# A change to a kernel

A Trainium2 kernel in raw Bass. Each change is traced through the code before it is run; then its result is given, and at the end why.

## The inputs

From the reference program:

~~~python
D_MODEL = 1024
BATCH = 1
SEQ = 1024
DEPTH = 1
D_PLE = 256
CONV_WIDTH = 4
NORM_EPS = 1e-6
RG_WIDTH = D_MODEL // 2
RG_BLOCKS = 8
RG_BLOCK = RG_WIDTH // RG_BLOCKS
RG_C = 8.0
GDN_HEADS = 8
GDN_DK = 128
GDN_DV = 128
GDN_KEY = GDN_HEADS * GDN_DK
GDN_VAL = GDN_HEADS * GDN_DV
GDN_CHUNK = 64
S5_WIDTH = D_MODEL // 2
S5_GROUP = 16
S5_GROUPS = S5_WIDTH // S5_GROUP
S5_STATE = 64
D_MIX = RG_WIDTH + GDN_VAL + S5_WIDTH
N_IN = 2 * RG_WIDTH + 2 * GDN_KEY + 2 * GDN_VAL + 2 * GDN_HEADS + 2 * S5_WIDTH
_first_inputs = first_inputs
_narrow_inputs = first_inputs
DEPTH_2 = 2
GRID_W = 64
CTX_LEN = 256
EPS = 1e-6
LSTM_HEADS = 4
LSTM_DIM = 128
LSTM_WIDTH = LSTM_HEADS * LSTM_DIM
LSTM_CONV = 5
LSTM_CHUNK = 128
ATTN_HEADS = 8
ATTN_KV_HEADS = 2
ATTN_GROUP = ATTN_HEADS // ATTN_KV_HEADS
ATTN_DIM = 64
ATTN_WINDOW = 128
ATTN_BLOCK = 128
ROPE_BASE = 10000.0
AB_IN = sum(AB_SPLITS)
AB_OFFSETS = tuple(sum(AB_SPLITS[:i + 1]) for i in range(len(AB_SPLITS) - 1))
def setup_inputs(seed=0):
    out = dict(first_inputs(seed))
    for name, value in second_inputs(seed + 1).items():
        if name != "x":
            out[name + "_2"] = value
    return out
def setup_inputs(seed=0):
    import zlib
    import numpy as np
    out = dict(_drawn_inputs(seed))
    spreads = {}
    factors = {'norm_mix_g_2': 4.158,
     'norm_ffn_g_2': 3.122,
     'ab_conv_w_2': 7.857,
     'ab_head_g_2': 8.0,
     'gm_ln_g_2': 3.088,
     'gm_ln_b_2': 3.931,
     'gm_b_s_2': 3.008}
    for name, (base, spread) in spreads.items():
        noise = np.random.default_rng([zlib.crc32(name.encode()), seed]).standard_normal(out[name].shape)
        drawn = base * np.exp(spread * noise) if base else spread * noise
        out[name] = jnp.asarray(drawn.astype(out[name].dtype))
    for name, factor in factors.items():
        out[name] = (out[name] * factor).astype(out[name].dtype)
    return out
~~~

## The kernel

This version passes the check below. Parts that the changes do not touch are left out, as marked.

~~~python
from contextlib import ExitStack
import numpy as np
import concourse.bass as bass
from concourse import mybir
F32 = mybir.dt.float32
I32 = mybir.dt.int32
U32 = mybir.dt.uint32
ALU = mybir.AluOpType
ACT = mybir.ActivationFunctionType
AX = mybir.AxisListType
P = 128
SEQ = 1024
D = 1024
NT = SEQ // P
KD = D // P
BANK = 512
# ... lines 17 to 23 left out
        self.eng, self.sem, self.n, self.off = eng, sem, 0, 0
# ... lines 25 to 42 left out
        self.nc, self.name, self.ctx, self.sems = nc, name, ExitStack(), []
    def sb(self, name, shape, dt=F32):
        return self.ctx.enter_context(self.nc.sbuf_tensor(f"{self.name}_{name}", shape, dt))
    def sem(self, name):
        self.sems.append(self.nc.alloc_semaphore(f"{self.name}_{name}"))
        return self.sems[-1]
# ... lines 49 to 63 left out
        block = st.block()
# ... lines 65 to 78 left out
        def _(eng):
            with nc.allow_non_contiguous_dma(reason="one value per channel"):
                for i, name in enumerate(("norm_g", "ple_norm_g")):
                    eng.dma_start(C.gain[:, i, :], A[name][0].rearrange("(k p) -> p k", p=P)).then_inc(s_g, 16)
            eng.wait_ge(s_g, 32)
def stage_norm(nc, C, name, X, XT, gain, shift, nt=NT, src=None, rows_out=None, keep=None):
# ... lines 85 to 92 left out
        s_tr, s_evv, s_eva = st.sem("turned"), st.sem("evac_v"), st.sem("evac_a")
        s_rows = [st.sem("rows0"), st.sem("rows1")]
        block = st.block()
        @block.sync
        def _(eng):
            if src is not None:
                for t in range(nt):
                    eng.dma_start(X[:, t, :], src[t * P:(t + 1) * P, :]).then_inc(s_load[t], 16)
            if rows_out is not None:
                for t in range(nt):
                    eng.wait_ge(s_xn, t + 1)
                    eng.dma_start(rows_out[t * P:(t + 1) * P, :], xn[:, t % 2, :]).then_inc(s_rows[t % 2], 16)
                for q in range(2):
                    eng.wait_ge(s_rows[q], 16 * (nt // 2))
        @block.scalar
        def _(eng):
            def root(t):
                if src is not None:
                    eng.wait_ge(s_load[t], 16)
                eng.activation(junk[:, :], X[:, t, :], ACT.Square, accum_out=ssq[:, t:t + 1]).then_inc(s_ssq, 1)
                eng.wait_ge(s_ssq, t + 1)
                eng.activation(rms[:, t:t + 1], ssq[:, t:t + 1], ACT.Sqrt, bias=C.eps[:, 0:1], scale=1.0 / D).then_inc(s_rms, 1)
# ... lines 115 to 167 left out
    dst = ([("rgx", i) for i in range(4)] + [("rgg", i) for i in range(4)] + [("q", i) for i in range(8)]
           + [("k", i) for i in range(8)] + [("v", i) for i in range(8)] + [("z", i) for i in range(8)]
           + [("u", i) for i in range(4)] + [("s5g", i) for i in range(4)])
# ... lines 171 to 179 left out
        sq = st.sb("sq", [P, SEQ])
# ... lines 181 to 187 left out
        s_cv, s_cvd, s_out, s_sq, s_ss, s_nr, s_st = (st.sem(x) for x in ("cv", "cvchain", "out", "sq", "ss", "nr", "st"))
        s_sil = st.sem("sil")
        s_nd = st.sem("nd")
        block = st.block()
# ... lines 192 to 259 left out
            def root(n):
                eng.wait_ge(s_ss, lidx[n] + 1)
                if lidx[n]:
                    eng.wait_ge(s_nd, lidx[n])
                for half in range(2):
                    ins = eng.activation(nrm[:, half * 512:(half + 1) * 512], C.ps[6 + half][:, :], ACT.Sqrt, bias=C.eps[:, 0:1])
                ins.then_inc(s_nr, 1)
# ... lines 267 to 343 left out
def stage_softplus(nc, C, name, x, out, n, w, negate=False):
    with Stage(nc, name) as st:
        ab, e, u, ln, r = (st.sb(s, [n, w]) for s in ("abs", "e", "u", "ln", "r"))
        s_e, s_u, s_ln, s_a, s_v = (st.sem(s) for s in ("e", "u", "ln", "act", "dve"))
        block = st.block()
        @block.scalar
        def _(eng):
            step = Steps(eng, s_a)
            step(eng.activation(ab[:, :], x, ACT.Abs))
            eng.activation(e[:, :], ab[:, :], ACT.Exp, scale=-1.0).then_inc(s_e, 1)
            eng.wait_ge(s_u, 1)
            eng.activation(ln[:, :], u[:, :], ACT.Ln).then_inc(s_ln, 1)
# ... lines 356 to 374 left out
        par = ctx.enter_context(nc.sbuf_tensor("gdn_par", [8, 4], F32))
# ... lines 376 to 378 left out
            s_p, s_v = st.sem("par"), st.sem("dve")
            block = st.block()
            @block.sync
            def _(eng):
                with nc.allow_non_contiguous_dma(reason="one value per head"):
                    eng.dma_start(par[:, 0:1], A["gdn_a_log"].rearrange("a h -> h a")).then_inc(s_p, 16)
                    eng.dma_start(par[:, 1:2], A["gdn_dt_bias"].rearrange("a h -> h a")).then_inc(s_p, 16)
            @block.vector
            def _(eng):
                eng.wait_ge(s_p, 32)
                eng.tensor_scalar(xa[:, :], S.ab[:, 1, :], par[:, 1:2], None, ALU.add).then_inc(s_v, 1)
# ... lines 390 to 394 left out
            cols = st.sb("cols", [P, NT, 4, HEADS])
# ... lines 396 to 400 left out
            def _(eng):
                eng.activation(ea, par[:, 0:1], ACT.Exp).then_inc(s_ea, 1)
                eng.activation(R[:, 1, :], S.ab[:, 0, :], ACT.Sigmoid).then_inc(s_be, 1)
                eng.wait_ge(s_G, 1)
                eng.activation(R[:, 2, :], R[:, 0, :], ACT.Exp).then_inc(s_eG, 1)
                eng.wait_ge(s_d, 1)
                eng.activation(R[:, 4, :], g[:, :], ACT.Exp).then_inc(s_dec, 1)
# ... lines 408 to 425 left out
            def _(eng):
                eng.wait_ge(s_neg, 1)
                eng.wait_ge(s_dec, 1)
                for n in range(NT):
                    for i, q in enumerate((0, 1, 3, 4)):
                        c = (n * 4 + i) * HEADS
                        ins = eng.transpose(C.ps[0][:, c:c + HEADS], R[:, q, n * P:(n + 1) * P], C.ident[0:8, 0:8])
                ins.then_inc(s_col, 1)
            @block.sync
            def _(eng):
                eng.wait_ge(s_neg, 1)
                eng.dma_start(S.d["grow"], R[:, 0:3, :]).then_inc(s_st, 16)
                eng.wait_ge(s_cc, 1)
                eng.dma_start(S.d["gcol"], cols[:, :, :, :].rearrange("p n q h -> p n (q h)")).then_inc(s_st, 16)
                eng.wait_ge(s_st, 32)
def stage_gdn(nc, C, A, S, MIX, X):
    GH = 4
    LV = 7
    with Stage(nc, "gdn") as st:
        g2 = range(2)
        def two(name, shape):
            return [st.sb(f"{name}{g}", shape) for g in g2]
# ... lines 448 to 451 left out
        bcs = [two("bc", [P, 3, GH, P]), spare[2:4]]
        cols = [two(f"col{par}", [P, 4, HEADS]) for par in range(2)]
# ... lines 454 to 458 left out
        def sems(name):
            return [st.sem(f"{name}{g}") for g in g2]
# ... lines 461 to 465 left out
        s_lm, s_lw, s_z, s_c = st.sem("lmask"), st.sem("lmaskw"), st.sem("zero"), st.sem("chain")
        block = st.block()
        names = ("k", "q", "v")
        def f(t):
            return t[:, :, :].rearrange("p h c -> p (h c)")
# ... lines 471 to 696 left out
        sq = st.sb("sq", [P, 2, SEQ])
        z = st.sb("z", [P, 2, SEQ])
        rt = st.sb("rt", [P, 2, SEQ])
        gn = st.sb("gn", [P, 1])
        s_g, s_sq, s_ss, s_rt, s_v, s_f = (st.sem(x) for x in ("gain", "sq", "ss", "rt", "dve", "final"))
        s_zz = [st.sem("z0"), st.sem("z1")]
        md = Modulation(st, C, A, S, room_of(X), mod, cond, first, count)
        block = st.block()
# ... lines 705 to 717 left out
            def root(h):
                for half in range(2):
                    eng.wait_ge(s_ss, 2 * h + half + 1)
                    if h >= 2:
                        eng.wait_ge(s_f, h - 1)
                    eng.activation(rt[:, h % 2, half * 512:(half + 1) * 512], C.ps[2 * (h % 2) + half][:, :], ACT.Sqrt,
                                   bias=C.eps[:, 0:1], scale=1.0 / P).then_inc(s_rt, 1)
# ... lines 725 to 768 left out
            def _(eng):
                with nc.allow_non_contiguous_dma(reason="one value per channel"):
                    eng.dma_start(lam[:, :], A["rg_lambda"][0].rearrange("(t p) -> p t", p=P)).then_inc(s_l, 16)
                eng.wait_ge(s_l, 16)
# ... lines 773 to 775 left out
            bias = st.sb("bias", [P, 2, RT])
# ... lines 777 to 779 left out
            gate = st.sb("gate", [P, RT, SEQ])
# ... lines 781 to 874 left out
        mult = st.sb("mult", [P, P])
# ... lines 876 to 886 left out
        Pm, Ps, M = st.sb("Pm", [P, GB, P]), st.sb("Ps", [P, GB, P]), st.sb("M", [P, GB, L, CG])
# ... lines 888 to 896 left out
        s_par, s_bc, s_c, s_u, s_io, s_v, s_a = (st.sem(s) for s in ("par", "b", "c", "u", "iota", "dve", "act"))
        s_dt, s_pi, s_pw, s_ct, s_prep = (st.sem(s) for s in ("dt", "powersin", "powers", "cturned", "prepared"))
        s_fr, s_cs, s_F, s_Q, s_T, s_H, s_Mt, s_Mc, s_B, s_Vp, s_vr, s_C, s_Y, s_D, s_st = (st.sem(s) for s in (
            "frame", "cossin", "F", "Q", "tables", "Hcopied", "Mturned", "Mcopied", "tablecopies", "Vps", "Vread", "states",
            "yps", "ycopied", "store"))
        s_pt, s_c2, s_sc = (st.sem(s) for s in ("parturned", "cond", "silu"))
        block = st.block()
# ... lines 904 to 1215 left out
        gate = st.sb("gate", [P, ST_, SEQ])
        w = st.sb("w", [P, ST_, S5_W])
        par = st.sb("par", [P, 2, ST_])
        s_y = [st.sem(f"y{t}") for t in range(ST_)]
        s_par, s_w, s_x, s_g, s_z, s_v, s_mm, s_sig, s_f, s_yd = (st.sem(x) for x in ("par", "w", "x", "gate", "z", "dve", "mm", "sig", "final", "yd"))
# ... lines 1221 to 1223 left out
        block = st.block()
        @block.gpsimd
        def _(eng):
            step = Steps(eng, s_gn)
            eng.wait_ge(s_ng, 32)
            norm_gains(eng, step, mod, gains, ng, one, 0)
# ... lines 1230 to 1272 left out
        def _(eng):
            eng.wait_ge(s_w, 16)
            eng.wait_ge(s_z, ST_)
            for t in range(ST_):
                for half in range(2):
                    for k in range(ST_):
                        ins = eng.matmul(C.ps[(2 * t + half) % 8][:, :], w[:, k, t * P:(t + 1) * P],
                                         z[:, k, half * 512:(half + 1) * 512], start=(k == 0), stop=(k == ST_ - 1))
                    ins.then_inc(s_mm, 1)
# ... lines 1282 to 1284 left out
def stage_gemm(nc, C, name, srcs, H, mode, gain_row=None):
# ... lines 1286 to 1293 left out
        s_sg, s_v, s_ev, s_g = st.sem("sig"), st.sem("dve"), st.sem("evac"), st.sem("gain")
        block = st.block()
# ... lines 1296 to 1322 left out
        def _(eng):
            if mode == "gate":
                for u in range(NC_ * NT):
                    eng.wait_ge(s_mm[0], u + 1)
                    if u >= 2:
                        eng.wait_ge(s_ev, u - 1)
                    eng.activation(tmp[:, u % 2, :], C.ps[(u % 4) * ns][:, :], ACT.Sigmoid).then_inc(s_sg, 1)
# ... lines 1330 to 1352 left out
def stage_rms_rows(nc, C, name, X, gain_row, dst=None):
# ... lines 1354 to 1357 left out
        s_g, s_ssq, s_rms, s_v, s_x, s_st = (st.sem(x) for x in ("gain", "ssq", "rms", "dve", "x", "store"))
        block = st.block()
        @block.sync
        def _(eng):
            eng.dma_start(gr[:, :], gain_row.partition_broadcast(P)).then_inc(s_g, 16)
            if dst is not None:
                for t in range(NT):
                    eng.wait_ge(s_x, t + 1)
                    eng.dma_start(dst[t * P:(t + 1) * P, :], X[:, t, :]).then_inc(s_st, 16)
                eng.wait_ge(s_st, 16 * NT)
        @block.scalar
        def _(eng):
            for t in range(NT):
                eng.activation(junk[:, :], X[:, t, :], ACT.Square, accum_out=ssq[:, t:t + 1]).then_inc(s_ssq, 1)
                eng.wait_ge(s_ssq, t + 1)
                eng.activation(rms[:, t:t + 1], ssq[:, t:t + 1], ACT.Sqrt, bias=C.eps[:, 0:1], scale=1.0 / D).then_inc(s_rms, 1)
        @block.vector
        def _(eng):
            step = Steps(eng, s_v)
            eng.wait_ge(s_g, 16)
            for t in range(NT):
                eng.wait_ge(s_rms, t + 1)
                step(eng.reciprocal(rstd[:, t:t + 1], rms[:, t:t + 1]))
                eng.scalar_tensor_tensor(X[:, t, :], X[:, t, :], rstd[:, t:t + 1], gr[:, :], ALU.mult, ALU.mult).then_inc(s_x, 1)
# ... lines 1382 to 1385 left out
        s_l, s_t, s_c = st.sem("load"), st.sem("turned"), st.sem("copied")
        block = st.block()
        @block.sync
        def _(eng):
            eng.dma_start(pr[:, :, :], A["p"][0, 0].rearrange("(t p) c -> p t c", p=P)).then_inc(s_l, 16)
        @block.tensor
        def _(eng):
            eng.wait_ge(s_l, 16)
            for k in range(KP):
                for half in range(2):
                    for t in range(4):
                        ins = eng.transpose(C.ps[2 * k + half][:, t * P:(t + 1) * P], pr[:, 4 * half + t, k * P:(k + 1) * P], C.ident[:, :])
                    ins.then_inc(s_t, 1)
        @block.vector
        def _(eng):
            for k in range(KP):
                for half in range(2):
                    eng.wait_ge(s_t, 2 * k + half + 1)
                    eng.tensor_copy(pT[:, k, half * BANK:(half + 1) * BANK], C.ps[2 * k + half][:, :]).then_inc(s_c, 1)
class Modulation:
    def __init__(self, st, C, A, S, room, mod, sc, first, count):
        self.C, self.A, self.S, self.mod, self.sc, self.first, self.count = C, A, S, mod, sc, first, count
        wx = room.rearrange("p (b k c) -> p b k c", b=2, k=KD)
        self.w = (wx[:, 0], wx[:, 1])
        self.row, self.brow = st.sb("modrow", [2, 2, BANK]), st.sb("modbias", [count, BANK])
# ... lines 1411 to 1422 left out
        C = self.C
# ... lines 1424 to 1469 left out
def stage_route(nc, C, name, HT, w_router, idx, gate, modulation=None):
    E, CAP = w_router.shape[1], 2 * SEQ // w_router.shape[1]
# ... lines 1472 to 1480 left out
        s_w, s_mm, s_d, s_e, s_v, s_aff, s_t, s_top, s_t2 = (st.sem(x) for x in ("w", "mm", "dif", "exp", "dve", "aff", "turned", "top", "turned2"))
# ... lines 1482 to 1487 left out
        block = st.block()
        @block.gpsimd
        def _(eng):
            if modulation:
                eng.wait_ge(s_ng, 32)
                eng.wait_ge(md.s_done, 1)
                norm_gains(eng, Steps(eng, s_gn), mod, gains, ng, one, layer)
        @block.sync
        def _(eng):
            with nc.allow_non_contiguous_dma(reason="short rows"):
                eng.dma_start(wr[:, :, :], w_router.rearrange("(k p) e -> p k e", p=P)).then_inc(s_w, 16)
                if modulation:
                    md.bias(eng)
                    md.load(eng, 0)
                    md.load(eng, 1)
                    eng.dma_start(ng[:, 0, :], A["norm_mix_g_2"][layer].rearrange("(k p) -> p k", p=P)).then_inc(s_ng, 16)
                    eng.dma_start(ng[:, 1, :], A["norm_ffn_g_2"][layer].rearrange("(k p) -> p k", p=P)).then_inc(s_ng, 16)
# ... lines 1505 to 1523 left out
        def _(eng):
            eng.wait_ge(s_d, 1)
            eng.activation(aff[:, :, :], aff[:, :, :], ACT.Exp).then_inc(s_e, 1)
            if modulation:
                md.rows(eng, range(count))
                md.finish(eng)
# ... lines 1530 to 1553 left out
def stage_moe(nc, C, name, X, xrows, yacc, idx, gate, gain, shift, wg, wu, wd, gt_row):
    E = wg.shape[0]
    HB = BANK
    TURNS = E // 2
    with Stage(nc, name) as st:
        two = range(2)
# ... lines 1560 to 1569 left out
        s_xv, s_xa, s_g, s_u, s_si, s_h, s_ht, s_hv, s_ha, s_y, s_y0, s_y1, s_z, s_v = (st.sem(x) for x in (
# ... lines 1571 to 1574 left out
        block = st.block()
# ... lines 1576 to 1669 left out
        def _(eng):
            def evac_x(i, q):
                eng.wait_ge(s_xt[q], i + 1)
                for k in range(4, KD):
                    ins = eng.activation(xT[:, k, :], C.ps[1][:, (k - 4) * P:(k - 3) * P], ACT.Identity,
                                         bias=shift[:, k:k + 1], scale=gain[:, k:k + 1])
# ... lines 1676 to 1741 left out
def stage_gmlp_v(nc, C, A, HT, V):
    NCV = GM_H // BANK
    with Stage(nc, "gmv") as st:
# ... lines 1745 to 1749 left out
        s_mm, s_gl, s_bn, s_ag, s_sd, s_v, s_o = (st.sem(x) for x in ("mm", "gelu", "bn", "aggr", "sd", "dve", "out"))
        block = st.block()
        @block.sync
        def _(eng):
            for c in range(NCV):
                if c >= 2:
                    eng.wait_ge(s_mm, NT * (c - 1))
                eng.dma_start(w[:, c % 2, :, :], A["gm_w_in_2"][0][:, GM_H + c * BANK:GM_H + (c + 1) * BANK]
                              .rearrange("(k p) c -> p k c", p=P)).then_inc(s_w[c % 2], 16)
# ... lines 1759 to 1770 left out
        def _(eng):
            for u in range(NCV * NT):
                c, t = u // NT, u % NT
                eng.wait_ge(s_mm, u + 1)
                eng.activation(V[:, t, c * BANK:(c + 1) * BANK], C.ps[u % 8][:, :], ACT.Gelu_apprx_tanh).then_inc(s_gl, 1)
            eng.wait_ge(s_ag, NT)
            eng.activation(sd[:, :], ag[:, :, 1], ACT.Sqrt, bias=C.eps[:, 0:1]).then_inc(s_sd, 1)
# ... lines 1778 to 1791 left out
def stage_gmlp_u(nc, C, name, A, HT, V, UT, part, parts):
# ... lines 1793 to 1795 left out
    with Stage(nc, name) as st:
# ... lines 1797 to 1807 left out
        s_p, s_wt, s_wc, s_uu, s_ug, s_ex, s_ec, s_m, s_v, s_o = (st.sem(x) for x in (
            "par", "wsturned", "wscopied", "ups", "ugelu", "exps", "excopied", "mixed", "dve", "out"))
        block = st.block()
# ... lines 1811 to 1858 left out
        def _(eng):
            for t in range(NU):
                for half in range(2):
                    eng.wait_ge(s_uu, 2 * t + half + 1)
                    eng.activation(UT[:, t, half * BANK:(half + 1) * BANK], C.ps[2 * (t % 2) + half][:, :], ACT.Gelu_apprx_tanh).then_inc(s_ug, 1)
# ... lines 1864 to 1883 left out
ML_H, CTX = 4, 256
ALL = CTX + SEQ
NA_ = ALL // P
AT_D = 64
def stage_ab_proj(nc, C, A, HA, S):
    w_in = A["ab_w_in_2"][0]
    AQ, AK, AV, AO, AG = 0, 512, 1024, 1536, 2048
    BQ, BK, BV = AG + 16, AG + 16 + 512, AG + 16 + 512 + 128
# ... lines 1892 to 1896 left out
    with Stage(nc, "abp") as st:
# ... lines 1898 to 1908 left out
        s_par, s_mm, s_ev, s_cv, s_o, s_v, s_pm, s_rp, s_rd, s_pad = (st.sem(x) for x in ("par", "mm", "ev", "conv", "out", "dve", "permps", "rope", "roped", "pad"))
        s_st = [st.sem("st0"), st.sem("st1")]
# ... lines 1911 to 1913 left out
        block = st.block()
# ... lines 1915 to 1919 left out
        def _(eng):
            def load(c, b):
                if c < 3:
                    eng.dma_start(w[:, b, :, :], w_in[:, chunk_cols[c]:chunk_cols[c] + BANK].rearrange("(k p) c -> p k c", p=P)).then_inc(s_w[b], 32)
                elif c == 3:
                    for g in range(2):
                        for t in range(4):
                            col = BQ + (g * 4 + t) * AT_D
# ... lines 1928 to 2001 left out
        def _(eng):
# ... lines 2003 to 2011 left out
            for n, (kind, i) in enumerate(tiles):
                eng.wait_ge(s_mm, n + 1)
                ps = [C.ps[4 * (n % 2) + b] for b in range(3)]
                if kind in ("q", "k"):
# ... lines 2016 to 2019 left out
                    for half in range(2):
                        at = CTX + 4 + 2 + half * BANK
# ... lines 2022 to 2049 left out
            for x in range(4):
                dst = (S.gi, S.gf)[x % 2][:, x // 2, :]
# ... lines 2052 to 2062 left out
        def _(eng):
# ... lines 2064 to 2072 left out
            for n, (kind, i) in enumerate(tiles):
                if kind in ("q", "k"):
# ... lines 2075 to 2077 left out
                    wt = cw[:, n, :]
# ... lines 2079 to 2083 left out
                elif kind in ("bq", "bk"):
                    i5 = n - 12
                    x = cv[:, i5 % 2, 0:SEQ]
                    dst = S.bq[:, i, :] if kind == "bq" else S.bk[:, :]
# ... lines 2088 to 2101 left out
        def _(eng):
            for n in range(12):
# ... lines 2104 to 2111 left out
                else:
                    eng.dma_start(S.d["m" + kind][rows, :], o[:, n % 2, CTX:]).then_inc(s_st[n % 2], 16)
# ... lines 2114 to 2116 left out
            for q in range(2):
                eng.wait_ge(s_st[q], 16 * 6)
                eng.wait_ge(s_vst[q], 16 * (NA_ // 2))
def stage_ml_rows(nc, C, S):
    W = 2 * ALL
    with Stage(nc, "mlr") as st:
        reset = st.sb("reset", [ML_H, W])
# ... lines 2124 to 2130 stand in the diff
        ch = lambda t, d: t[:, d, :].rearrange("p (n c) -> p n c", c=P)
        @block.vector
        def _(eng):
            step = Steps(eng, s_v)
            step(eng.memset(reset[:, :], 1.0))
            step(eng.memset(reset[:, 0:W:P], 0.0))
            step(eng.memset(m[:, :, 0:1], 0.0))
            step(eng.tensor_scalar(fl(en), fl(S.gsp), -1.0, None, ALU.mult))
# ... lines 2139 to 2145 left out
            for d in range(2):
                sh = [ML_H, NA_, P]
                step(eng.tensor_tensor(ch(al, d), m[:, d, 0:NA_].unsqueeze(2).to_broadcast(sh), ch(M, d), ALU.subtract))
                step(eng.tensor_tensor(ch(wt, d), ch(a, d), ch(M, d)[:, :, P - 1:P].to_broadcast(sh), ALU.subtract))
            eng.tensor_tensor(fl(en), fl(b), fl(M), ALU.add).then_inc(s_e, 1)
            eng.wait_ge(s_x, 3)
            step(eng.tensor_scalar(fl(wt), fl(wt), float(P ** -0.5), None, ALU.mult))
            for i, src in enumerate((M, al, en, a, wt)):
# ... lines 2154 to 2160 stand in the diff
            eng.activation(fl(al), fl(al), ACT.Exp).then_inc(s_x, 1)
            eng.activation(fl(wt), fl(wt), ACT.Exp).then_inc(s_x, 1)
            eng.activation(fl(en), fl(en), ACT.Exp, scale=-1.0).then_inc(s_x, 1)
        @block.tensor
        def _(eng):
# ... lines 2166 to 2185 stand in the diff
        g2 = range(2)
        def two(nm, shape):
# ... lines 2188 to 2207 stand in the diff
        def _(eng):
            def turn(i, par, later):
                n = i * 2 + par
                k, q, v, bc, col = (t[par] for t in (ks, qs, vs, bcs, cols))
                for g in g2:
                    t0 = at[g](n) * P
                    if later > 1:
                        eng.wait_ge(s_S[g], n - 1)
                        if out:
                            eng.wait_ge(s_h[g], n - 1)
                    chan = lambda x: x.rearrange("(h p) t -> p h t", p=P)
                    eng.dma_start(k[g][:, :, :], chan(S.d["mk"])[:, :, bass.ds(t0, P)]).then_inc(s_ld[par][g], 16)
# ... lines 2220 to 2226 stand in the diff
            by_pairs(eng, steps, turn)
        @block.gpsimd
        def _(eng):
            def turn(i, par, later):
                n = i * 2 + par
                for g in g2:
                    eng.wait_ge(s_ld[par][g], i * nld + nld)
                    if later:
                        eng.wait_ge(s_nm[g], n)
                    eng.tensor_tensor(qa[g][:, :, :], qs[par][g][:, :, :], bcs[par][g][:, 1], ALU.mult).then_inc(s_qa[g], 1)
# ... lines 2237 to 2240 left out
        def _(eng):
            if first:
                eng.wait_ge(s_z, 4)
            def turn(i, par, later):
                n = i * 2 + par
                k, q, v, bc, col = (t[par] for t in (ks, qs, vs, bcs, cols))
                for g in g2:
# ... lines 2248 to 2252 left out
                    ins.then_inc(s_kT[g], 1)
                    if out:
                        for h in range(GH):
                            ins = eng.matmul(b[g][:, h * P:(h + 1) * P], k[g][:, h, :], q[g][:, h, :], start=True, stop=True)
                        ins.then_inc(s_qk[g], 1)
                for g in g2:
                    if out:
                        eng.wait_ge(s_SD[g], n + 1)
                        eng.wait_ge(s_qa[g], n + 1)
                        if later:
# ... lines 2263 to 2278 stand in the diff
        def _(eng):
            def turn(i, par, later):
                n = i * 2 + par
                k, q, v, bc, col = (t[par] for t in (ks, qs, vs, bcs, cols))
                for g in g2:
                    eng.wait_ge(s_kT[g], n + 1)
                    for h in range(GH):
                        ins = eng.activation(kw[g][:, h, :], c[g][:, h * P:(h + 1) * P], ACT.Copy, scale=col[g][:, 1, h:h + 1])
                    ins.then_inc(s_kw[g], 1)
                    if out:
                        eng.wait_ge(s_df[g], n + 1)
                        eng.activation(f(DT[g]), f(DT[g]), ACT.Exp, scale=-1.0).then_inc(s_DT[g], 1)
            by_pairs(eng, steps, turn)
        @block.vector
        def _(eng):
# ... lines 2294 to 2300 stand in the diff
                k, q, v, bc, col = (t[par] for t in (ks, qs, vs, bcs, cols))
                if out:
                    for g in g2:
                        eng.wait_ge(s_ld[par][g], i * nld + nld)
                        for h in range(GH):
                            ins = eng.tensor_scalar(DT[g][:, h, :], bc[g][:, 0, h, :], col[g][:, 0, h:h + 1], 0.0, ALU.subtract, ALU.max)
                        ins.then_inc(s_df[g], 1)
                    for g in g2:
                        eng.wait_ge(s_DT[g], n + 1)
                        eng.wait_ge(s_qk[g], n + 1)
                        eng.scalar_tensor_tensor(f(SD[g]), b[g][:, :], scale, f(DT[g]), ALU.mult, ALU.mult).then_inc(s_sd0[g], 1)
                        eng.wait_ge(s_sd0[g], n + 1)
                        eng.tensor_tensor(SD[g][:, :, :], SD[g][:, :, :], masks[g][:, :].unsqueeze(1).to_broadcast([P, GH, P]),
                                          ALU.mult).then_inc(s_SD[g], 1)
                for g in g2:
# ... lines 2316 to 2390 stand in the diff
    GH = 4
    units = [(n, g) for n in range(NT) for g in range(2)]
    with Stage(nc, "attn") as st:
        madd = st.sb("madd", [P, LOC + P])
# ... lines 2395 to 2398 left out
        s_sk, s_sc, s_el, s_ec, s_m, s_e, s_v, s_p, s_tr, s_cp, s_pv, s_po = (
            st.sem(x) for x in ("sink", "scores", "evloc", "evctx", "max", "exp", "dve", "p", "turned", "copied", "pv", "out"))
        block = st.block()
        scale = AT_D ** -0.5
# ... lines 2403 to 2410 left out
        def _(eng):
            eng.dma_start(sink[:, :], A["ab_sink_2"][0].partition_broadcast(P)).then_inc(s_sk, 16)
        @block.tensor
        def _(eng):
            def scores(u):
                n, g = units[u]
                ps = slice(AT_D * g, AT_D * (g + 1))
                at, lo, nb = *blocks(n)[0], len(blocks(n))
# ... lines 2419 to 2457 left out
        def _(eng):
# ... lines 2459 to 2463 left out
            for u, (n, g) in enumerate(units):
                q = u % 2
                at, nb = blocks(n)[0][0], len(blocks(n))
# ... lines 2467 to 2490 left out
        def _(eng):
# ... lines 2492 to 2504 left out
            for u, (n, g) in enumerate(units):
# ... lines 2506 to 2513 left out
                for h in range(GH):
                    row = Sc[:, q, h, lo:]
# ... lines 2516 to 2522 left out
def first_block(nc, C, A, S, X, mod, gains, cond):
    with ExitStack() as ctx:
        S.ab = ctx.enter_context(nc.sbuf_tensor("ab", [8, 2, SEQ], F32))
        S.xr = ctx.enter_context(nc.sbuf_tensor("xr", [P, RG_W // P, SEQ], F32))
        with nc.sbuf_tensor("hT1", [P, KD, SEQ], F32) as HT:
# ... lines 2528 to 2530 left out
        with nc.sbuf_tensor("mix1", [P, (RG_W + GDN_W + S5_W) // P, SEQ], F32) as MIX:
# ... lines 2532 to 2537 left out
    with nc.sbuf_tensor("hT2", [P, KD, SEQ], F32) as HT, nc.sbuf_tensor("pT", [P, 2, SEQ], F32) as pT:
# ... lines 2539 to 2542 left out
def mixer_ab(nc, C, A, S, X, mod, gains):
    with ExitStack() as ctx:
        def sb(name, shape, c=ctx):
            return c.enter_context(nc.sbuf_tensor(name, shape, F32))
        S.bq, S.bk, S.kc, S.bv = sb("bq", [P, 4, SEQ]), sb("bk", [P, SEQ]), sb("kc", [P, CTX]), sb("bv", [P, NA_, P])
        with ExitStack() as rows:
            S.gi, S.gf = sb("gi", [ML_H, 2, ALL], rows), sb("gf", [ML_H, 2, ALL], rows)
            with nc.sbuf_tensor("hA", [P, KD, ALL], F32) as HA:
                stage_norm(nc, C, "n3", X, HA[:, :, CTX:], gains[:, 0, 0, 0, :], mod[:, 0, 0:KD, 0])
                with nc.sbuf_tensor("ctx", [P, CTX // P, D], F32) as CX:
                    stage_norm(nc, C, "n3c", CX, HA[:, :, 0:CTX], gains[:, 0, 0, 1, :], mod[:, 0, 0:KD, 1], nt=CTX // P, src=A["ctx_2"][0])
                stage_ab_proj(nc, C, A, HA, S)
            S.gsp = sb("gsp", [ML_H, 2, ALL], rows)
            flat = lambda t: t[:, :, :].rearrange("p d t -> p (d t)")
            stage_softplus(nc, C, "mlsp", flat(S.gf), flat(S.gsp), ML_H, 2 * ALL, negate=True)
            stage_ml_rows(nc, C, S)
        MB = sb("mixAB", [P, 8, SEQ])
# ... lines 2560 to 2567 stand in the diff
            stage_ml_out(nc, C, A, S, HX, MB)
        W = A["ab_w_out_2"][0]
        rows = plain_rows(W[0:512, :], 4) + [
            (slice(64 * g, 64 * g + 64), slice(4, 8), W[512 + 256 * g:768 + 256 * g, :].rearrange("(t d) c -> d t c", d=AT_D))
            for g in range(2)]
        stage_gemm(nc, C, "abo", [(MB, rows, 8)], X, "add", gain_row=S.d["mod"][0, 2 * D:3 * D])
def mixer_gmlp(nc, C, A, S, X, mod, gains):
    PARTS = 2
    with nc.sbuf_tensor("hG", [P, KD, SEQ], F32) as HT, nc.sbuf_tensor("vG", [P, NT, GM_H], F32) as V:
        stage_norm(nc, C, "n5", X, HT, gains[:, 1, 0, 0, :], mod[:, 1, 0:KD, 0])
        stage_gmlp_v(nc, C, A, HT, V)
        with nc.sbuf_tensor("uT", [P, GM_H // P // PARTS, SEQ], F32) as UT:
# ... lines 2580 to 2584 left out
def ffn(nc, C, A, S, X, mod, gains, l, modulation=None):
    gain, shift = gains[:, l, 1, 0, :], mod[:, l, 3 * KD:4 * KD, 0]
    E = A["moe_w_router_2"].shape[2]
    with nc.sbuf_tensor(f"idx{l}", [P, E], U32) as idx, nc.sbuf_tensor(f"gates{l}", [P, E], F32) as gate:
        with nc.sbuf_tensor(f"hF{l}", [P, KD, SEQ], F32) as HT:
            stage_norm(nc, C, f"nf{l}", X, HT, gain, shift, rows_out=S.d["xrows"])
            stage_route(nc, C, f"route{l}", HT, A["moe_w_router_2"][l], idx, gate, modulation)
        stage_moe(nc, C, f"moe{l}", X, S.d["xrows"], S.d["yacc"], idx, gate, gain, shift,
                  A["moe_w_gate_2"][l], A["moe_w_up_2"][l], A["moe_w_down_2"][l], S.d["mod"][l, 5 * D:6 * D])
def build(nc, A, out):
    C, S = Names(), Names()
# ... lines 2596 to 2602 stand in the diff
            return ctx.enter_context(nc.sbuf_tensor(name, shape, F32))
        C.ident, C.ones, C.up_incl, C.low_incl = (sb(x, [P, P]) for x in ("ident", "ones", "up_incl", "low_incl"))
        C.eps, C.gain = sb("eps", [P, 1]), sb("gain", [P, 2, KD])
        C.ps = [ctx.enter_context(nc.psum_tensor(f"ps{b}", [P, BANK], F32)) for b in range(8)]
        mod, gains = sb("mod", [P, 2, 6 * KD, 2]), sb("gains", [P, 2, 2, 2, KD])
# ... lines 2608 to 2616 left out
def rope_tables():
# ... lines 2618 to 2620 left out
    row, col = (tok // grid).astype(np.float32), (tok % grid).astype(np.float32)
# ... lines 2622 to 2631 left out
    A = {k[3:]: nc.dram_tensor(k, a.shape, mybir.dt.from_np(a.dtype), kind="ExternalInput").ap() for k, a in arrays.items()}
# ... lines 2633 to 2636 left out
~~~

## The check

Each version is built for the chip and then run in the instruction-level simulator with its race detector on. The run must end, and the outputs must be finite and agree with the reference within bounds. A version can fail by a data race, a semaphore race, a deadlock, NaN or inf, wrong values, a read of memory that it has not written, or a refusal by the build. The simulator fills memory that was never written with NaN and refuses most reads of bytes that still belong to an earlier tile.

## Change 1, to the kernel above

~~~diff
--- before.py
+++ after.py
@@ -2124,7 +2124,7 @@
         b, a, M, wt, al, en = (st.sb(x, [ML_H, 2, ALL]) for x in ("b", "a", "M", "wt", "alpha", "eneg"))
         m = st.sb("m", [ML_H, 2, NA_ + 1])
         B = st.sb("B", [ML_H, 5, ALL])
-        cols = st.sb("cols", [P, 2, NA_, 2, ML_H])
+        cols = st.sb("cols", [P, 2, NA_, 3, ML_H])
         s_v, s_e, s_x, s_t, s_c, s_cc, s_st = (st.sem(x) for x in ("dve", "toexp", "exp", "natural", "cols", "colscopied", "store"))
         block = st.block()
         fl = lambda t: t[:, :, :].rearrange("p d t -> p (d t)")
@@ -2154,7 +2154,7 @@
                 eng.tensor_copy(B[:, i, 0:CTX], src[:, 1, 0:CTX][:, ::-1]).then_inc(s_t, 1)
                 eng.tensor_copy(B[:, i, CTX:], src[:, 1, CTX:][:, ::-1]).then_inc(s_t, 1)
             eng.wait_ge(s_c, 1)
-            eng.tensor_copy(cols[:, :, :, :, :].rearrange("p d n x h -> p (d n x h)"), C.ps[0][:, 0:2 * NA_ * 2 * ML_H]).then_inc(s_cc, 1)
+            eng.tensor_copy(cols[:, :, :, :, :].rearrange("p d n x h -> p (d n x h)"), C.ps[0][:, 0:2 * NA_ * 3 * ML_H]).then_inc(s_cc, 1)
         @block.scalar
         def _(eng):
             eng.wait_ge(s_e, 1)
@@ -2166,20 +2166,20 @@
             eng.wait_ge(s_t, 10)
             for d in range(2):
                 for n in range(NA_):
-                    for x in range(2):
-                        c = ((d * NA_ + n) * 2 + x) * ML_H
-                        row = (a, wt)[x][:, 0, :] if d == 0 else B[:, 3 + x, :]
+                    for x in range(3):
+                        c = ((d * NA_ + n) * 3 + x) * ML_H
+                        row = (a, wt, en)[x][:, 0, :] if d == 0 else B[:, (3, 4, 2)[x], :]
                         ins = eng.transpose(C.ps[0][:, c:c + ML_H], row[:, n * P:(n + 1) * P], C.ident[0:ML_H, 0:ML_H])
             ins.then_inc(s_c, 1)
         @block.sync
         def _(eng):
             eng.wait_ge(s_t, 10)
-            for x, t in enumerate((M, al, en)):
+            for x, t in enumerate((M, al)):
                 eng.dma_start(S.d["mrow"][:, 0, x, :], t[:, 0, :]).then_inc(s_st, 16)
                 eng.dma_start(S.d["mrow"][:, 1, x, :], B[:, x, :]).then_inc(s_st, 16)
             eng.wait_ge(s_cc, 1)
             eng.dma_start(S.d["mcol"], cols[:, :, :, :, :].rearrange("p d n x h -> p d n (x h)")).then_inc(s_st, 16)
-            eng.wait_ge(s_st, 112)
+            eng.wait_ge(s_st, 80)
 def stage_mlstm(nc, C, S, name, steps, fwd_at, bwd_at, Cst, Nst, HX, first):
     GH = ML_H
     with Stage(nc, name) as st:
@@ -2188,20 +2188,21 @@
             return [st.sb(f"{nm}{g}", shape) for g in g2]
         def sems(nm):
             return [st.sem(f"{nm}{g}") for g in g2]
-        DT, SD, qa, kw, rt = (two(x, [P, GH, P]) for x in ("DT", "SD", "qa", "kw", "rt"))
+        DT, SD, qa, kw = (two(x, [P, GH, P]) for x in ("DT", "SD", "qa", "kw"))
+        rt = two("rt", [P, GH])
         ks, qs, vs = ([two(f"{x}{par}", [P, GH, P]) for par in g2] for x in ("k", "q", "v"))
-        bcs = [two(f"bc{par}", [P, 3, GH, P]) for par in g2]
-        cols = [two(f"col{par}", [P, 2, GH]) for par in g2]
+        bcs = [two(f"bc{par}", [P, 2, GH, P]) for par in g2]
+        cols = [two(f"col{par}", [P, 3, GH]) for par in g2]
         s_ld = [sems(f"load{par}") for par in g2]
-        s_kT, s_qk, s_kw, s_df, s_DT, s_sd0, s_SD, s_qa, s_nm, s_up, s_h, s_S, s_rt, s_r2 = (sems(x) for x in (
-            "kTps", "qkps", "kw", "dif", "DT", "sd0", "SD", "qa", "numps", "upps", "h", "state", "rt", "recip"))
+        s_kT, s_qk, s_kw, s_df, s_DT, s_sd0, s_SD, s_qa, s_nm, s_up, s_h, s_S, s_N, s_rt, s_r2 = (sems(x) for x in (
+            "kTps", "qkps", "kw", "dif", "DT", "sd0", "SD", "qa", "numps", "upps", "h", "state", "norm", "rt", "recip"))
         s_z = st.sem("zero")
         a, b, c, d = ([C.ps[4 * g + i] for g in g2] for i in range(4))
         block = st.block()
         f = lambda t: t[:, :, :].rearrange("p h c -> p (h c)")
         at = (fwd_at, bwd_at)
         out = HX is not None
-        nld = (7 if out else 4) * 16
+        nld = (6 if out else 4) * 16
         masks = (C.up_incl, C.low_incl)
         scale = float(P ** -0.5)
         @block.sync
@@ -2220,7 +2221,7 @@
                     eng.dma_start(v[g][:, :, :], S.d["mv"][bass.ds(t0, P), :].rearrange("t (h e) -> t h e", h=GH)).then_inc(s_ld[par][g], 16)
                     eng.dma_start(col[g][:, :, :].rearrange("p x h -> p (x h)"),
                                   S.d["mcol"][:, g, bass.ds(at[g](n), 1), :].rearrange("p a c -> p (a c)")).then_inc(s_ld[par][g], 16)
-                    for x in (range(3) if out else (1,)):
+                    for x in (range(2) if out else (1,)):
                         eng.dma_start(bc[g][:, x, :, :], S.d["mrow"][:, g, x, bass.ds(t0, P)].partition_broadcast(P)).then_inc(s_ld[par][g], 16)
                     if out:
                         eng.dma_start(q[g][:, :, :], chan(S.d["mq"])[:, :, bass.ds(t0 - CTX, P)]).then_inc(s_ld[par][g], 16)
@@ -2263,16 +2264,16 @@
                             eng.wait_ge(s_h[g], n)
                         for h in range(GH):
                             hs = slice(h * P, (h + 1) * P)
-                            eng.matmul(a[g][:, hs], v[g][:, h, :], SD[g][:, h, :], start=True, stop=False)
-                            eng.matmul(a[g][:, hs], Cst[g][:, h, :], qa[g][:, h, :], start=False, stop=True)
-                            eng.matmul(d[g][:, hs], C.ones[:, :], SD[g][:, h, :], start=True, stop=False)
-                            ins = eng.matmul(d[g][:, hs], Nst[g][:, h, :], qa[g][:, h, :], start=False, stop=True)
+                            eng.matmul(a[g][:, hs], SD[g][:, h, :], v[g][:, h, :], start=True, stop=False)
+                            eng.matmul(a[g][:, hs], qa[g][:, h, :], Cst[g][:, h, :], start=False, stop=True)
+                            eng.matmul(d[g][:, h:h + 1], SD[g][:, h, :], C.ones[:, 0:1], start=True, stop=False)
+                            ins = eng.matmul(d[g][:, h:h + 1], qa[g][:, h, :], Nst[g][:, h:h + 1], start=False, stop=True)
                         ins.then_inc(s_nm[g], 1)
                     eng.wait_ge(s_kw[g], n + 1)
                     for h in range(GH):
                         hs = slice(h * P, (h + 1) * P)
                         eng.matmul(b[g][:, hs], kw[g][:, h, :], v[g][:, h, :], start=True, stop=True)
-                        ins = eng.matmul(c[g][:, hs], kw[g][:, h, :], C.ones[:, :], start=True, stop=True)
+                        ins = eng.matmul(d[g][:, GH + h:GH + h + 1], kw[g][:, h, :], C.ones[:, 0:1], start=True, stop=True)
                     ins.then_inc(s_up[g], 1)
             by_pairs(eng, steps, turn)
         @block.scalar
@@ -2294,7 +2295,7 @@
             if first:
                 for g in g2:
                     eng.memset(f(Cst[g]), 0.0).then_inc(s_z, 1)
-                    eng.memset(f(Nst[g]), 0.0).then_inc(s_z, 1)
+                    eng.memset(Nst[g][:, :], 0.0).then_inc(s_z, 1)
                 eng.wait_ge(s_z, 4)
             def turn(i, par, later):
                 n = i * 2 + par
@@ -2316,75 +2317,87 @@
                     edge = P - 1 if g == 0 else 0
                     if out:
                         eng.wait_ge(s_nm[g], n + 1)
-                        eng.scalar_tensor_tensor(f(rt[g]), d[g][:, :], -1.0, bc[g][:, 2].rearrange("p h c -> p (h c)"), ALU.mult, ALU.max).then_inc(s_rt[g], 1)
+                        eng.scalar_tensor_tensor(rt[g][:, :], d[g][:, 0:GH], -1.0, col[g][:, 2, :], ALU.mult, ALU.max).then_inc(s_rt[g], 1)
                         eng.wait_ge(s_rt[g], n * 2 + 1)
-                        eng.tensor_tensor(f(rt[g]), f(rt[g]), d[g][:, :], ALU.max).then_inc(s_rt[g], 1)
+                        eng.tensor_tensor(rt[g][:, :], rt[g][:, :], d[g][:, 0:GH], ALU.max).then_inc(s_rt[g], 1)
                         eng.wait_ge(s_rt[g], n * 2 + 2)
-                        eng.reciprocal(f(rt[g]), f(rt[g])).then_inc(s_r2[g], 1)
+                        eng.reciprocal(rt[g][:, :], rt[g][:, :]).then_inc(s_r2[g], 1)
                         eng.wait_ge(s_r2[g], n + 1)
-                        dst = HX[g][:, :, bass.ds((at[g](n) - CTX // P) * P, P)]
-                        eng.tensor_tensor(dst, a[g][:, :].rearrange("p (h t) -> p h t", h=GH), rt[g][:, :, :], ALU.mult).then_inc(s_h[g], 1)
+                        dst = HX[g][:, bass.ds(at[g](n) - CTX // P, 1), :, :].rearrange("p a h c -> p (a h) c")
+                        eng.tensor_tensor(dst, a[g][:, :].rearrange("p (h t) -> p h t", h=GH),
+                                          rt[g][:, :].unsqueeze(2).to_broadcast([P, GH, P]), ALU.mult).then_inc(s_h[g], 1)
                     else:
                         eng.wait_ge(s_ld[par][g], i * nld + nld)
                     eng.wait_ge(s_up[g], n + 1)
                     for h in range(GH):
                         hs = slice(h * P, (h + 1) * P)
                         eng.scalar_tensor_tensor(Cst[g][:, h, :], Cst[g][:, h, :], bc[g][:, 1, h, edge:edge + 1], b[g][:, hs], ALU.mult, ALU.add)
-                        ins = eng.scalar_tensor_tensor(Nst[g][:, h, :], Nst[g][:, h, :], bc[g][:, 1, h, edge:edge + 1], c[g][:, hs], ALU.mult, ALU.add)
-                    ins.then_inc(s_S[g], 1)
+                    eng.tensor_tensor(Nst[g][:, :], Nst[g][:, :], bc[g][:, 1, :, edge], ALU.mult).then_inc(s_N[g], 1)
+                    eng.wait_ge(s_N[g], n + 1)
+                    eng.tensor_tensor(Nst[g][:, :], Nst[g][:, :], d[g][:, GH:2 * GH], ALU.add).then_inc(s_S[g], 1)
             by_pairs(eng, steps, turn)
 def stage_ml_out(nc, C, A, S, HX, MB):
     with Stage(nc, "mlo") as st:
-        hh, sq, rt = (st.sb(x, [P, 2, SEQ]) for x in ("h", "sq", "rt"))
+        hh, sq = (st.sb(x, [P, 2, ML_H, P]) for x in ("h", "sq"))
+        ss, rt = (st.sb(x, [P, NT, ML_H]) for x in ("ss", "rt"))
         og = st.sb("og", [P, ML_H, SEQ])
         hg = st.sb("hg", [P, ML_H])
-        s_l, s_h, s_sq, s_ss, s_rt, s_v, s_f = (st.sem(x) for x in ("load", "h", "sq", "ss", "rt", "dve", "final"))
+        s_hg, s_og, s_h, s_sq, s_rt, s_r, s_n, s_tr, s_f, s_gg = (st.sem(x) for x in (
+            "headgain", "gate", "h", "square", "root", "recip", "normed", "turned", "final", "gained"))
         block = st.block()
         @block.sync
         def _(eng):
             with nc.allow_non_contiguous_dma(reason="one value per channel"):
-                eng.dma_start(hg[:, :], A["ab_head_g_2"][0].rearrange("(t p) -> p t", p=P)).then_inc(s_l, 16)
-            eng.dma_start(og[:, :, :], S.d["mo"].rearrange("(t p) s -> p t s", p=P)).then_inc(s_l, 16)
+                eng.dma_start(hg[:, :], A["ab_head_g_2"][0].rearrange("(t p) -> p t", p=P)).then_inc(s_hg, 16)
+            eng.dma_start(og[:, :, :], S.d["mo"].rearrange("(t p) s -> p t s", p=P)).then_inc(s_og, 16)
         @block.vector
         def _(eng):
-            step = Steps(eng, s_v)
-            def add(h):
-                eng.tensor_tensor(hh[:, h % 2, :], HX[0][:, h, :], HX[1][:, h, :], ALU.add).then_inc(s_h, 1)
+            def add(t):
+                if t >= 2:
+                    eng.wait_ge(s_tr, t - 1)
+                    eng.wait_ge(s_sq, ML_H * (t - 1))
+                eng.tensor_tensor(hh[:, t % 2], HX[0][:, t], HX[1][:, t], ALU.add).then_inc(s_h, 1)
             add(0)
-            eng.wait_ge(s_l, 32)
+            for t in range(NT):
+                if t + 1 < NT:
+                    add(t + 1)
+                eng.wait_ge(s_rt, t + 1)
+                eng.reciprocal(rt[:, t, :], rt[:, t, :]).then_inc(s_r, 1)
+                eng.wait_ge(s_r, t + 1)
+                eng.wait_ge(s_h, t + 1)
+                eng.tensor_tensor(hh[:, t % 2], hh[:, t % 2], rt[:, t, :].unsqueeze(2).to_broadcast([P, ML_H, P]),
+                                  ALU.mult).then_inc(s_n, 1)
+                if t == 0:
+                    eng.wait_ge(s_gg, ML_H)
+                eng.wait_ge(s_tr, t + 1)
+                ts = slice(t * P, (t + 1) * P)
+                eng.tensor_tensor(MB[:, 0:ML_H, ts], C.ps[t % 2][:, :].rearrange("p (h c) -> p h c", h=ML_H), og[:, :, ts],
+                                  ALU.mult).then_inc(s_f, 1)
+        @block.scalar
+        def _(eng):
+            def root(t):
+                eng.wait_ge(s_h, t + 1)
+                for h in range(ML_H):
+                    eng.activation(sq[:, t % 2, h, :], hh[:, t % 2, h, :], ACT.Square, accum_out=ss[:, t, h:h + 1]).then_inc(s_sq, 1)
+                eng.wait_ge(s_sq, ML_H * (t + 1))
+                eng.activation(rt[:, t, :], ss[:, t, :], ACT.Sqrt, bias=C.eps[:, 0:1], scale=1.0 / P).then_inc(s_rt, 1)
+            root(0)
+            root(1)
+            eng.wait_ge(s_hg, 16)
+            eng.wait_ge(s_og, 16)
             for h in range(ML_H):
-                if h + 1 < ML_H:
-                    if h >= 1:
-                        eng.wait_ge(s_f, h)
-                        eng.wait_ge(s_sq, h)
-                    add(h + 1)
-                r = rt[:, h % 2, :]
-                eng.wait_ge(s_rt, 2 * h + 2)
-                step(eng.reciprocal(r, r))
-                step(eng.scalar_tensor_tensor(r, r, hg[:, h:h + 1], hh[:, h % 2, :], ALU.mult, ALU.mult))
-                eng.tensor_tensor(MB[:, h, :], r, og[:, h, :], ALU.mult).then_inc(s_f, 1)
-        @block.scalar
-        def _(eng):
-            for h in range(ML_H):
-                eng.wait_ge(s_h, h + 1)
-                if h >= 2:
-                    eng.wait_ge(s_ss, 2 * (h - 1))
-                eng.activation(sq[:, h % 2, :], hh[:, h % 2, :], ACT.Square).then_inc(s_sq, 1)
-                for half in range(2):
-                    eng.wait_ge(s_ss, 2 * h + half + 1)
-                    if h >= 2:
-                        eng.wait_ge(s_f, h - 1)
-                    eng.activation(rt[:, h % 2, half * BANK:(half + 1) * BANK], C.ps[2 * (h % 2) + half][:, :], ACT.Sqrt,
-                                   bias=C.eps[:, 0:1], scale=1.0 / P).then_inc(s_rt, 1)
+                eng.activation(og[:, h, :], og[:, h, :], ACT.Copy, scale=hg[:, h:h + 1]).then_inc(s_gg, 1)
+            for t in range(2, NT):
+                root(t)
         @block.tensor
         def _(eng):
-            for h in range(ML_H):
-                eng.wait_ge(s_sq, h + 1)
-                if h >= 2:
-                    eng.wait_ge(s_rt, 2 * (h - 1))
-                for half in range(2):
-                    eng.matmul(C.ps[2 * (h % 2) + half][:, :], C.ones[:, :], sq[:, h % 2, half * BANK:(half + 1) * BANK],
-                               start=True, stop=True).then_inc(s_ss, 1)
+            for t in range(NT):
+                eng.wait_ge(s_n, t + 1)
+                if t >= 2:
+                    eng.wait_ge(s_f, t - 1)
+                for h in range(ML_H):
+                    ins = eng.transpose(C.ps[t % 2][:, h * P:(h + 1) * P], hh[:, t % 2, h, :], C.ident[:, :])
+                ins.then_inc(s_tr, 1)
 def stage_attn(nc, C, A, S, MB):
     LOC = 3 * P
     KW = LOC + CTX
@@ -2560,8 +2573,8 @@
         stage_attn(nc, C, A, S, MB)
         with ExitStack() as state:
             Cst = [sb(f"stateC{g}", [P, ML_H, P], state) for g in range(2)]
-            Nst = [sb(f"stateN{g}", [P, ML_H, P], state) for g in range(2)]
-            HX = [sb(f"hx{g}", [P, ML_H, SEQ], state) for g in range(2)]
+            Nst = [sb(f"stateN{g}", [P, ML_H], state) for g in range(2)]
+            HX = [sb(f"hx{g}", [P, NT, ML_H, P], state) for g in range(2)]
             NCX = CTX // P
             stage_mlstm(nc, C, S, "mlc", NCX, lambda n: n * 1, lambda n: n * -1 + (NCX - 1), Cst, Nst, None, True)
             stage_mlstm(nc, C, S, "mlx", NT, lambda n: n + NCX, lambda n: n * -1 + (NCX + NT - 1), Cst, Nst, HX, False)
@@ -2596,7 +2609,7 @@
     scratch = dict(rgg=[RG_W, SEQ], q=[GDN_W, SEQ], k=[GDN_W, SEQ], v=[GDN_W, SEQ], z=[GDN_W, SEQ], u=[S5_W, SEQ],
                    s5g=[S5_W, SEQ], y5=[S5_W, SEQ], pad=[P, 8], grow=[HEADS, 3, SEQ], gcol=[P, NT, 4 * HEADS],
                    mod=[2, 6 * D], xrows=[SEQ, D], yacc=[SEQ, D], mq=[512, SEQ], mk=[512, ALL], mo=[512, SEQ], mv=[ALL, 512],
-                   mrow=[ML_H, 2, 3, ALL], mcol=[P, 2, NA_, 2 * ML_H])
+                   mrow=[ML_H, 2, 2, ALL], mcol=[P, 2, NA_, 3 * ML_H])
     S.d = {k: nc.dram_tensor(f"scratch_{k}", shape, F32, kind="Internal").ap() for k, shape in scratch.items()}
     with ExitStack() as ctx:
         def sb(name, shape):
~~~

### Trace

**Step 1. Hunks in order.**
- `stage_ml_rows`: `cols` grows to `[P, 2, NA_, 3, ML_H]`; the copy from `C.ps[0]` widens; the transposes gain `en`; `mrow` loses `en`; the final `s_st` wait becomes 80.
- `stage_mlstm` declarations: `rt` is `[P, GH]`, `bcs` hold 2 rows, `cols` 3 rows; new semaphores `s_N`; `nld` is 6 or 4 DMAs.
- Its sync queue: `range(2)` for `bc`.
- Its PE queue: operands swapped into `a`; denominators go to `d[:, 0:4]`; the normaliser update moves from bank `c` to `d[:, 4:8]`.
- Its vector queue: memset of the small `Nst`; narrow `rt` ops; new `HX` layout; `Nst` updated by two ops with `s_N`.
- `stage_ml_out` rewritten: token-major squares, scaling of `og`, transposes into `C.ps[0..1]`.
- `Nst`, `HX`, `mrow`, `mcol` shapes.

**Step 2. Row stage.** Is everything still inside one bank? Columns total 2·10·3·4 = 240. The last index is ((1·10+9)·3+2)·4 = 236, ending at 240, below 512. `B` is filled in the order `(M, al, en, a, wt)`, so `(3, 4, 2)[x]` gives a, wt, en. The vector engine passes `eng.wait_ge(s_x, 3)` before the ten copies, so PE's `eng.wait_ge(s_t, 10)` also covers the Exp on `en`. DMAs: 2·2 + 1 = 5, giving 80. The 12 values per block match `mcol`'s `3 * ML_H`. Consistent.

**Step 3. Load counts.** With output: k, v, col, two bc rows, q = 6 DMAs, 96 per turn. Without: k, v, col, bc row 1 = 4, or 64. For turn n=2 (i=1, par=0), the wait is 192 with output, which is both loads of slot 0. Slot reuse needs `s_S` and `s_h` at n-1 = 1, so turn 0 is finished. `col[:, 2]` is read before `s_h`, and `bc[:, 1]` before `s_S`. Slots are safe.

**Step 4. Mathematics of the swap.** `matmul` gives `lhsT.T @ rhs`. `SD` is [source, target], so `SD` as lhsT with `v` gives [target, channel]. `qa` with `Cst` gives the same layout. `SD` with a ones column gives the row sum per target, and `qa` with `Nst[:, h:h+1]` adds the carried part. `kw` with ones gives [key channel, 1], the normaliser. `en` now sits with target on partitions in `col[:, 2, :]`. The values agree with the former layout.

**Step 5. Accumulation bits.** Could a later start destroy an open group in `d`? For h=0, `d[:, 0:1]` is started then accumulated, and only then does h=1 start. PE keeps matmuls in order. The update's starts on columns 4 to 7 come after all four groups close. The Trainium skill's PSUM page says `first_mm` clears bits and not data, so columns 0 to 3 keep their sums. No wrong value comes from this.

**Step 6. Who uses bank `d` and when?** `d[g]` is `C.ps[4*g+3]`, bank 3 or 7. The PE queue for one g, with output, is:
`ins.then_inc(s_nm[g], 1)`, `eng.wait_ge(s_kw[g], n + 1)`, then matmuls to `b[g]` and to `d[g][:, GH + h:GH + h + 1]`.
The vector queue, released by that same `s_nm[g]`, runs `scalar_tensor_tensor(rt, d[g][:, 0:GH], ...)` and then `tensor_tensor(rt, rt, d[g][:, 0:GH], ALU.max)`.
Is there an edge from those reads back to the update matmuls? `s_kw[g]` comes from the scalar engine after `s_kT[g]` and has no link to `s_rt` or `s_h`. For n=0, g=0, `s_kw[0]`≥1 can be met before the numerators finish. PE then proceeds directly while the vector engine starts reading the same bank.
Previously the normaliser update wrote `c[g]`, bank 2 or 6, while the vector engine read bank 3 or 7. That separation is gone. The columns differ, 0–3 against 4–7, but both accesses cover 128 partitions, hence the same bank and all quadrants. The Trainium skill's PSUM page states that disjoint columns of one bank × quadrant still collide between PE and VectorE, corrupting reads and raising an error.

**Step 7. Does another wait close it?** In a middle turn, n=3, the only waits between numerator and update are `s_nm` 4 as an increment and `s_kw` 4 as a wait. `s_h[g]` at n guards turn n's numerator against turn n-1's reads, not this update. The wait on `s_h` at n+1 does not exist on PE. In the last turn, n=7, the same pair runs. The pairing occurs in every output turn. The context-only stage has `out` false and no denominator reads, so it is free of it. The fault remains open in `mlx`.

**Step 8. State update.** The `Nst` multiply follows `s_up[g]`, which follows PE's reads of `Nst`. The add waits `s_N` n+1. `s_S` sits on the last op, after the `Cst` updates in the vector FIFO. The first turn's memset is covered by `s_z` 4. PE's `s_S` wait before the next turn is probably in unprinted lines 2248–2252, so nothing is concluded from it.

**Step 9. Output stage.** Can it lock? Vector: add(0), add(1), then waits `s_rt` 1. Scalar: root(0), root(1), then four `og` scalings. Vector normalises slot 0, waits `s_gg` 4, then `s_tr` 1; PE needs only `s_n` 1. add(2) needs `s_tr` 1 and `s_sq` 4. add(7) needs `s_tr` 6 and `s_sq` 24, both complete by iteration 6. PE at t=7 needs `s_f` 6, supplied after t=5. No cycle. `accum_out` with `scale=1.0 / P` reproduces the mean square. The transpose gives channel by token, which fits `MB` and `og`. PE and vector use alternate banks 0 and 1, and reuse is guarded by `s_f`.

**Step 10. Weighing.** Shapes, counts, mathematics and the rewritten output stage hold. The one fault is in bank `d`: update matmuls are unordered with the vector reads of the denominators, met in the first turn of `mlx`. The bytes are disjoint, so a detector working on bytes alone would stay silent; one that observes banks would report a conflict. The forecast is a PSUM bank conflict, a data race.

Verdict before the run: it fails with a data race (chance of passing: 32 in 100).

### Result

The version failed with a data race.

~~~text
PsumBankConflict: PSUM bank conflict (core 0): DVE READ(ps3) and the earlier PE WRITE(ps3) both use PSUM bank 3, partitions 0-31, and nothing orders them: the earlier instruction is PE instruction #5100 and engine DVE is only synchronized with PE instructions through #5092.
Prior Instruction I-11852 :  PE Matmult out=[dt.float32@ps3_set+7:[[512, 128], [1, 1]]] in=[dt.float32@ones_set:[[128, 128], [1, 1]], dt.float32@mlx_kw0_set+384:[[512, 128], [1, 128]]] start_tensor_calc=True stop_tensor_calc=True tile_size=(128, 128) tile_position=(0, 0)  update:S[mlx_upps0]++1
Current Instruction I-12219 : DVE TensorScalarPtr wait:S[mlx_numps0]>=1 out=[dt.float32@mlx_rt0_set:[[4, 128], [1, 4]]] in=[dt.float32@ps3_set:[[512, 128], [1, 4]], -1, dt.float32@mlx_col00_set+8:[[12, 128], [1, 4]]] op0=AluOpType.mult reverse0=False op1=AluOpType.max reverse1=False apply_transpose=False is_tensor_scalar_addr=False is_scalar_tensor_tensor=True is_tensor_tensor_scan=False negate_second_output=False  update:S[mlx_rt0]++1
Prior Instruction Traceback:
  File 
~~~

## Trying a fix

Step 6 found it: PE #5100, the h=3 update into ps3+7, meets DVE I-12219's read of ps3 columns 0 to 3, while DVE is synchronized only through #5092. The update needs another bank; `c[g]`, free after `s_kw`, needs no new wait. No other printed bank shares this slip.

~~~diff
--- before.py
+++ after.py
@@ -2274,5 +2274,5 @@
                         hs = slice(h * P, (h + 1) * P)
                         eng.matmul(b[g][:, hs], kw[g][:, h, :], v[g][:, h, :], start=True, stop=True)
-                        ins = eng.matmul(d[g][:, GH + h:GH + h + 1], kw[g][:, h, :], C.ones[:, 0:1], start=True, stop=True)
+                        ins = eng.matmul(c[g][:, h:h + 1], kw[g][:, h, :], C.ones[:, 0:1], start=True, stop=True)
                     ins.then_inc(s_up[g], 1)
             by_pairs(eng, steps, turn)
@@ -2335,5 +2335,5 @@
                     eng.tensor_tensor(Nst[g][:, :], Nst[g][:, :], bc[g][:, 1, :, edge], ALU.mult).then_inc(s_N[g], 1)
                     eng.wait_ge(s_N[g], n + 1)
-                    eng.tensor_tensor(Nst[g][:, :], Nst[g][:, :], d[g][:, GH:2 * GH], ALU.add).then_inc(s_S[g], 1)
+                    eng.tensor_tensor(Nst[g][:, :], Nst[g][:, :], c[g][:, 0:GH], ALU.add).then_inc(s_S[g], 1)
             by_pairs(eng, steps, turn)
 def stage_ml_out(nc, C, A, S, HX, MB):
~~~

The update lands in bank 2 or 6 after `s_kw` shows the scalar reads of `c[g]` done, and the vector engine reads it after `s_up`. Bank `d` is rewritten only after `s_h`. The risk is the next turn's writes to `c[g]`: their wait is likely on `s_S` in left-out lines, as the former normaliser in `c` needed. The new read carries `s_S` itself. A hidden fault in the rewritten output stage is the smaller risk. Chance of passing: 88 in 100.

The patched version passed the check.

The run confirms that the conflict in bank `d` is gone and that no further fault shows in the simulator; the patched version was not run on a chip. The patch cures the fault without a new wait. It gives up only the placement of the normaliser sums in `d[g]`; the narrow sums stay. That the next turn's writes to `c[g]` wait on `s_S` was guessed at left-out lines. The passing run agrees with it but does not show those lines.

## Why change 1 failed

The rule that decides the case is on the Trainium skill's PSUM page: two engines must be kept apart by bank and 32-partition quadrant, not by address. Before the change the normaliser update wrote `c[g]`, whose scalar reads `s_kw` closes and whose vector read waits for `s_up`, so the denominators had bank `d` to themselves.

A chip would be harmed whenever the accesses overlap. The skill page reports `PSUM_COLLISION`, status 1004 and mostly wrong reads, disjoint columns included. This kernel on a chip: not run.

The trace in hindsight. Step 6 decided it, and step 7 rightly found no later wait that closes the gap.

Step 8 leaves PE's `s_S` wait to unprinted lines and draws nothing from it. The patched version rests on that wait for the next turn's writes to `c[g]`. The result settles the doubt in step 10 about the detector: it observes banks, and it reports the pair although the columns differ. The patched version keeps the printed code behind steps 2 and 9 and the load counts of step 3, and it passed.

To carry over. When a change moves a matmul output into another PSUM bank, list every scalar or vector access to that bank in the quadrants that the matmul writes, and check that a wait or a chain of waits orders each against the matmul. Disjoint columns in the same quadrant do not replace that wait.
